# A change to a kernel

A Trainium2 kernel in Tile for eight cores. Each change is traced through the code before it is run; then its result is given, and at the end why.

## The inputs

From the reference program:

~~~python
D_MODEL = 2048
BATCH = 1
SEQ = 256
DEPTH = 1
HEAD_DIM = 128
N_HEAD_SLOTS = 8
DILATED_GROUPS = ((128, 1), (512, 4), (2048, 16))
N_GROUPS = len(DILATED_GROUPS)
ATTN_WIDTH = N_HEAD_SLOTS * HEAD_DIM
POOL_WINDOWS = (2, 4, 8, 16)
N_POOL_GROUPS = len(POOL_WINDOWS)
POOL_WIDTH = D_MODEL // 2
POOL_GROUP = POOL_WIDTH // N_POOL_GROUPS
N_BRANCHES = 2
SPLIT_SIZES = (N_GROUPS * ATTN_WIDTH,
               N_GROUPS * ATTN_WIDTH,
               N_GROUPS * ATTN_WIDTH,
               ATTN_WIDTH,
               POOL_WIDTH,
               POOL_WIDTH,
               N_BRANCHES * D_MODEL)
IN_WIDTH = sum(SPLIT_SIZES)
DEEPNORM_ALPHA = (2.0 * DEPTH) ** 0.25
DEEPNORM_BETA = (8.0 * DEPTH) ** -0.25
LN_EPS = 1e-5
NEG_INF = -1e30
kernel_name = "hybrid_dilated_attn_pool_gated_deepnorm"
_drawn_inputs = setup_float32
def setup_float32(seed: int = 0) -> dict:
    key = jax.random.key(0)
    ks = jax.random.split(key, 11)
    f32 = jnp.float32
    x = jax.random.normal(ks[0], (BATCH, SEQ, D_MODEL), f32)
    w_in = jax.random.normal(ks[1], (DEPTH, D_MODEL, IN_WIDTH), f32) * D_MODEL ** -0.5
    b_gate = jax.random.normal(ks[2], (DEPTH, N_BRANCHES * D_MODEL), f32) * 0.02
    w_pool = jax.random.normal(ks[3], (DEPTH, N_POOL_GROUPS, POOL_GROUP, POOL_GROUP), f32) * POOL_GROUP ** -0.5
    pool_scale = 1.0 + 0.02 * jax.random.normal(ks[4], (DEPTH, POOL_WIDTH), f32)
    w_proj_attn = jax.random.normal(ks[5], (DEPTH, ATTN_WIDTH, D_MODEL), f32) * ATTN_WIDTH ** -0.5 * DEEPNORM_BETA
    w_proj_pool = jax.random.normal(ks[6], (DEPTH, POOL_WIDTH, D_MODEL), f32) * POOL_WIDTH ** -0.5 * DEEPNORM_BETA
    w_out = jax.random.normal(ks[7], (DEPTH, D_MODEL, D_MODEL), f32) * D_MODEL ** -0.5 * DEEPNORM_BETA
    ln_gamma = 1.0 + 0.02 * jax.random.normal(ks[8], (DEPTH, D_MODEL), f32)
    ln_beta = 0.02 * jax.random.normal(ks[9], (DEPTH, D_MODEL), f32)
    return {"x": x, "w_in": w_in, "b_gate": b_gate, "w_pool": w_pool, "pool_scale": pool_scale,
            "w_proj_attn": w_proj_attn, "w_proj_pool": w_proj_pool, "w_out": w_out,
            "ln_gamma": ln_gamma, "ln_beta": ln_beta}
def setup_float32(seed=0):
    import zlib
    import numpy as np
    out = dict(_drawn_inputs(seed))
    spreads = {}
    factors = {'b_gate': 8.0,
     'pool_scale': 8.0,
     'w_proj_attn': 3.109,
     'ln_gamma': 2.862,
     'ln_beta': 2.783}
    for name, (base, spread) in spreads.items():
        noise = np.random.default_rng([zlib.crc32(name.encode()), seed]).standard_normal(out[name].shape)
        drawn = base * np.exp(spread * noise) if base else spread * noise
        out[name] = __import__('jax').numpy.asarray(drawn.astype(out[name].dtype))
    for name, factor in factors.items():
        out[name] = (out[name] * factor).astype(out[name].dtype)
    return out
def setup_inputs():
    return {k: jnp.asarray(v).astype(jnp.bfloat16) for k, v in setup_float32(0).items()}
~~~

## The kernel

This version passes the check below.

~~~python
import concourse.bass as bass
import concourse.tile as tile
from concourse import mybir
from concourse.libnrt import (
    TRN2_NUM_CORES_PER_NODE as NODE,
    PhysicalAddress,
    get_dma_mask_from_physical,
    logical_to_physical_core_id,
)
F32 = mybir.dt.float32
BF16 = mybir.dt.bfloat16
I32 = mybir.dt.int32
ACTF = mybir.ActivationFunctionType
ALU = mybir.AluOpType
AX = mybir.AxisListType
ET = mybir.EngineType
ALPHA = 2.0 ** 0.25
EPS = 1e-5
RES = 2.375
BR = RES / (2 * ALPHA)
SCALE = 128.0 ** -0.5
ALLC = ("core_a", "core_b", "hbm")
def input_shard_spec():
    return {
        "w_pool": (None, ("core_a", "core_b"), None, "hbm"),
        "pool_scale": (None, ALLC),
        "w_proj_attn": (None, None, ALLC),
        "w_proj_pool": (None, None, ALLC),
        "w_out": (None, None, ALLC),
        "ln_gamma": (None, ALLC),
        "ln_beta": (None, ALLC),
    }
def kernel(tc, ins, outs):
    nc = tc.nc
    x, w_in, out = ins["x"], ins["w_in"], outs[0]
    wcol = w_in[0].rearrange("(k p) (n c) -> p k n c", p=128, c=256)
    with (
        tc.sbuf_pool(name="sb", bufs=1) as sb,
        tc.sbuf_pool(name="wp", bufs=4) as wp,
        tc.psum_pool(name="ps", bufs=1) as ps,
        tc.manual_schedule(engines={ET.PE, ET.SP, ET.Activation, ET.Pool, ET.DVE}),
    ):
        def S(shape, dt, name):
            return sb.tile(shape, dt, name=name)
        def P(shape, dt, tag, name):
            return ps.tile(shape, dt, name=name, tag=tag)
        mm = nc.tensor.matmul
        x_sb = [S([128, 2, 256], BF16, f"x{i}") for i in range(2)]
        xT = [S([128, 2, 256], BF16, f"xT{i}") for i in range(2)]
        xq = S([128, 128], BF16, "xq")
        xTq = S([128, 128], BF16, "xTq")
        every_q = S([128, 8, 128], BF16, "every_q")
        xo = S([128, 2, 128], BF16, "xo")
        xTo = S([128, 256], BF16, "xTo")
        every_x = S([128, 8, 256], BF16, "every_x")
        xres = S([128, 2, 256], BF16, "xres")
        wpool = S([128, 2, 128], BF16, "wpool")
        gam = S([128, 256], BF16, "gam")
        bet = S([128, 256], BF16, "bet")
        prm = S([5, 128], BF16, "prm")
        cmf = S([128, 2, 4, 256], BF16, "cmf")
        va = S([128, 2, 2, 128], BF16, "va")
        vb = S([128, 2, 128], BF16, "vb")
        uo = S([128, 4, 128], BF16, "uo")
        every_ya = S([128, 8, 256], BF16, "every_ya")
        every_yp = S([128, 8, 256], BF16, "every_yp")
        every_m = [[S([128, 8, 128], BF16, f"every_m{j}{t}") for t in range(2)] for j in range(2)]
        every_st = [S([128, 8, 6], F32, f"every_st{t}") for t in range(2)]
        every_o = [[S([128, 2, 256], BF16, f"every_o{t}{d}") for d in range(4)] for t in range(2)]
        shared = [every_q, every_x, cmf, va, vb, uo, every_ya, every_yp, *every_m[0], *every_m[1], *every_st, *every_o[0], *every_o[1]]
        ident = S([128, 128], BF16, "ident")
        ones = S([128, 512], BF16, "ones")
        nc.gpsimd.memset(ones[:], 1.0)
        nc.gpsimd.affine_select(ident[:], ones[:, 0:128], [[-1, 128]], ALU.is_equal, 0.0, base=0, channel_multiplier=1)
        def ld_x(eng, i):
            eng.dma_start(out=x_sb[i][:], in_=x[0, :, i * 256:(i + 1) * 256].rearrange("(t p) c -> p t c", p=128))
        def arms(engines):
            for arm in tc.SwitchCoreId(engines, n=4 * NODE):
                phys = [logical_to_physical_core_id(lg, arm.node_id_4 & 1, trn_type="TRN2") for lg in range(NODE)]
                lg = phys.index(arm.pa.phys)
                yield arm, phys, lg, lg % 8
        wdma = nc.sync.dma_start
        w0 = [wp.tile([128, 4, 2, 256] if i == 2 else [128, 2, 4, 256], BF16, name=("cm0", "cm1", "tm0", "cm2")[i], tag="w") for i in range(4)]
        for arm, phys, lg, rank in arms([ET.SP]):
            p_, h_ = divmod(rank, 2)
            c0, cz = h_ * 12 + p_, h_ * 8 + 36 + p_
            ld_x(nc.sync, 0)
            def static_cm(i, w):
                for kk in range(2):
                    wdma(out=w[:, kk, 0:3, :], in_=wcol[:, 2 * i + kk, c0:c0 + 9:4, :])
                wdma(out=w[:, :, 3, :], in_=wcol[:, 2 * i:2 * i + 2, cz, :])
            w = w0[0]
            wdma(out=w[:, 0, 0, :], in_=wcol[:, 0, c0, :])
            wdma(out=w[:, 0, 1:3, :], in_=wcol[:, 0, c0 + 4:c0 + 9:4, :])
            wdma(out=w[:, :, 3, :], in_=wcol[:, 0:2, cz, :])
            ld_x(nc.sync, 1)
            wdma(out=xq[:], in_=x[0, h_ * 128:h_ * 128 + 128, 512 + p_ * 128:640 + p_ * 128])
            wdma(out=w[:, 1, 0:3, :], in_=wcol[:, 1, c0:c0 + 9:4, :])
            static_cm(1, w0[1])
            t0_, dt_ = h_ * 8 + 24 + p_, h_ * 4 + 4
            for kk in range(4):
                wdma(out=w0[2][:, kk], in_=wcol[:, kk, t0_:t0_ + dt_ + 1:dt_, :])
            wdma(out=xo[:], in_=x[0, :, 1024 + rank * 128:1152 + rank * 128].rearrange("(t p) c -> p t c", p=128))
            static_cm(2, w0[3])
        pid = nc.sync.partition_id()
        pair = pid // 2
        hb = pid % 2
        wt = dict(zip((("cm", 0), ("cm", 1), ("tm", 0), ("cm", 2)), w0))
        def ld_cm(i):
            w = wt["cm", i] = wp.tile([128, 2, 4, 256], BF16, name=f"cm{i}", tag="w")
            for kk in range(2):
                wdma(out=w[:, kk, 0:3, :], in_=wcol[:, 2 * i + kk, bass.ds(hb * 12 + pair, 3, step=4), :])
                if kk == 0:
                    wdma(out=w[:, :, 3, :], in_=wcol[:, 2 * i:2 * i + 2, bass.ds(hb * 8 + 36 + pair, 1), :].rearrange("p k n c -> p k (n c)"))
        def ld_tm(i):
            w = wt["tm", i] = wp.tile([128, 4, 2, 256], BF16, name=f"tm{i}", tag="w")
            wdma(out=w[:, :, 0, :], in_=wcol[:, 4 * i:4 * i + 4, bass.ds(hb * 8 + 24 + pair, 1), :].rearrange("p k n c -> p k (n c)"))
            wdma(out=w[:, :, 1, :], in_=wcol[:, 4 * i:4 * i + 4, bass.ds(hb * 12 + 28 + pair, 1), :].rearrange("p k n c -> p k (n c)"))
        def ld_g(i):
            w = wt["g", i] = wp.tile([128, 4, 2, 256], BF16, name=f"g{i}", tag="w")
            return [
                wdma(out=w[:, :, b, :], in_=wcol[:, 4 * i:4 * i + 4, bass.ds(pid + 48 + 8 * b, 1), :].rearrange("p k n c -> p k (n c)"))
                for b in range(2)]
        def ld_p(i):
            w = wt["p", i] = S([128, 8, 256], BF16, "p1") if i == 1 else wp.tile([128, 8, 256], BF16, name=f"p{i}", tag="w")
            src = (ins["w_proj_attn"][0], ins["w_proj_pool"][0], ins["w_out"][0, 0:1024], ins["w_out"][0, 1024:2048])[i]
            v = src.rearrange("(r p) d -> p r d", p=128)
            return [wdma(out=w[:, 4 * h:4 * h + 4, :], in_=v[:, 4 * h:4 * h + 4, :]) for h in range(2)]
        def ld_small():
            for b in range(2):
                wdma(out=prm[2 * b:2 * b + 2, :],
                     in_=ins["b_gate"][0, b * 2048:(b + 1) * 2048].rearrange("(h j c) -> h j c", h=8, c=128)[bass.ds(pid, 1), :, :].rearrange("h j c -> (h j) c"))
            wdma(out=prm[4:5, :], in_=ins["pool_scale"][0:1, :])
            wdma(out=wpool[:], in_=ins["w_pool"][0, 0].rearrange("(a p) d -> p a d", p=128))
            wdma(out=gam[:], in_=ins["ln_gamma"][0].partition_broadcast(128))
            wdma(out=bet[:], in_=ins["ln_beta"][0].partition_broadcast(128))
            wdma(out=xres[:], in_=x[0].rearrange("(t p) (h c) -> p t h c", p=128, h=8)[:, :, bass.ds(pid, 1), :].rearrange("p t h c -> p t (h c)"))
        loads = [(ld_cm, i) for i in range(3, 8)] + [(ld_tm, i) for i in range(1, 4)] + [(ld_small,)] + [(ld_g, i) for i in range(4)] + [(ld_p, i) for i in range(4)]
        def after(dmas, insts):
            for d in dmas:
                for i in insts:
                    tc.add_manual_dep(d.ins, i.ins.name, mybir.DependencyInfo(mybir.DependencyClass.Sync, mybir.DependencyReason.DATA),
                                      reason="keep the DMA queues free for an exchange")
        def load_next():
            nxt = loads.pop(0)
            dmas = nxt[0](*nxt[1:])
            if nxt[0] is ld_small:
                load_next()
            return dmas
        vpid = nc.vector.partition_id()
        Di = S([128, 256], I32, "Di")
        nc.gpsimd.iota(Di[:], [[-1, 256]], base=128, channel_multiplier=1)
        obi = S([128, 256], I32, "obi")
        nc.gpsimd.iota(obi[:], [[1, 256]], base=1, channel_multiplier=0)
        Bi = [S([128, 256], I32, f"Bi{b}") for b in range(2)]
        for b in range(2):
            nc.gpsimd.iota(Bi[b][:], [[1, 256]], base=-128 * b, channel_multiplier=-1)
        epst = S([128, 1], F32, "epst")
        nc.gpsimd.memset(epst[:], EPS * (RES / ALPHA) ** 2)
        w4 = S([128, 4], F32, "w4")
        for g, w in enumerate((2, 4, 8, 16)):
            nc.gpsimd.memset(w4[:, g:g + 1], float(w))
        Df = S([128, 256], F32, "Df")
        mask = S([128, 3, 256], F32, "mask")
        ge = S([128, 256], F32, "ge")
        tmpi = S([128, 256], I32, "tmpi")
        tmpf = S([128, 256], F32, "tmpf")
        wv = S([128, 1], F32, "wv")
        rc = S([128, 256], F32, "rc")
        band = [S([128, 256], BF16, f"band{b}") for b in range(2)]
        Bf = S([128, 256], F32, "Bf")
        b1 = S([128, 256], F32, "b1")
        def const_a():
            nc.vector.tensor_copy(Df[:], Di[:])
            nc.vector.tensor_scalar(ge[:], Df[:], 0.0, None, ALU.is_ge)
            nc.vector.tensor_scalar(tmpf[:], Df[:], 128.0, None, ALU.is_le)
            nc.vector.tensor_tensor(mask[:, 0, :], ge[:], tmpf[:], ALU.mult)
        def const_b(g):
            nc.vector.tensor_scalar(tmpi[:], Di[:], (0, 3, 15)[g], None, ALU.bitwise_and)
            nc.vector.tensor_copy(tmpf[:], tmpi[:])
            nc.vector.scalar_tensor_tensor(mask[:, g, :], tmpf[:], 0.0, ge[:], ALU.is_equal, ALU.mult)
        def const_c():
            nc.vector.tensor_scalar(mask[:], mask[:], 1e30, -1e30, ALU.mult, ALU.add)
            nc.vector.tensor_copy(wv[:], w4[:, bass.ds(vpid // 2, 1)])
            nc.vector.tensor_copy(rc[:], obi[:])
            nc.vector.tensor_scalar(rc[:], rc[:], wv[:], None, ALU.min)
            nc.vector.reciprocal(rc[:], rc[:])
        def const_d(b):
            nc.vector.tensor_copy(Bf[:], Bi[b][:])
            nc.vector.tensor_scalar(b1[:], Bf[:], wv[:], None, ALU.is_lt)
            nc.vector.scalar_tensor_tensor(b1[:], Bf[:], 0.0, b1[:], ALU.is_ge, ALU.mult)
            nc.vector.tensor_tensor(b1[:], b1[:], rc[:], ALU.mult)
            nc.vector.scalar_tensor_tensor(band[b][:], Bf[:], 0.0, b1[:], ALU.is_equal, ALU.subtract)
        consts = [const_a, lambda: const_b(1), lambda: const_b(2), const_c, lambda: const_d(0), lambda: const_d(1)]
        with tc.collective(replica_groups=[list(range(8))], shared_outs=[t[:] for t in shared], sems=12) as cc:
            def bcast(dst, src, k, pat="R p f -> S p R f"):
                inc = cc.remote_dma_broadcast_einops(dst, src, remote_sem=cc.sems[k], repeat=pat)
                cc.wait_inc(cc.sems[k], inc, acquire=[dst])
            def pair_exchange(k, plan, acquire):
                for arm in tc.SwitchCoreId([ET.Pool], n=4 * NODE):
                    phys = [logical_to_physical_core_id(lg, arm.node_id_4 & 1, trn_type="TRN2") for lg in range(NODE)]
                    lg = phys.index(arm.pa.phys)
                    moves = plan(lg % 2)
                    trs, used = [], 0
                    for to_mate, n, src, dst in moves:
                        pd = phys[lg ^ 1] if to_mate else phys[lg]
                        engines = ((1 << n) - 1) << used
                        used += n
                        assert get_dma_mask_from_physical(arm.pa.phys, pd) & engines == engines
                        pa = PhysicalAddress.from_phys(pd)
                        trs.append(bass.RemoteDMATransfer(
                            dma_engine_mask=engines, srcs=[src],
                            dsts=[bass.Dst(dst, rid=pa.rid, pnc=pa.pnc, write_sem=cc.sems[k].sem)],
                            alu_op=bass.HOSTGEN_ALU_COPY))
                    cc.remote_dma_fused(trs)
                cc.wait_inc(cc.sems[k], 16, acquire=acquire)
            pcm = [P([128, 2, 256], F32, f"b{s}", f"pcm{s}") for s in range(4)]
            pwarm = P([128, 512], F32, "b5", "pwarm")
            def xpose(i):
                if i == 0:
                    for kk in range(2):
                        px = P([128, 256], BF16, f"b{6 + kk}", f"px0{kk}")
                        for t in range(2):
                            nc.tensor.transpose(px[:, t * 128:(t + 1) * 128], x_sb[0][:, t, kk * 128:(kk + 1) * 128], ident[:])
                        nc.vector.tensor_copy(xT[0][:, kk, :], px[:])
                    return
                px = P([128, 2, 256], BF16, f"b{6 + i % 2}", f"px{i}")
                for kk in range(2):
                    for t in range(2):
                        nc.tensor.transpose(px[:, kk, t * 128:(t + 1) * 128], x_sb[i][:, t, kk * 128:(kk + 1) * 128], ident[:])
                nc.vector.tensor_copy(xT[i][:], px[:])
            def xTk(k):
                if k < 4:
                    return xT[k // 2][:, k % 2, :]
                if k < 8:
                    return every_q[:, 2 * (k - 4):2 * (k - 4) + 2, :].rearrange("p a b -> p (a b)")
                return every_x[:, k - 8, :]
            def qshare():
                pxq = P([128, 128], BF16, "b6", "pxq")
                nc.tensor.transpose(pxq[:], xq[:], ident[:])
                nc.scalar.copy(xTq[:], pxq[:])
                bcast(every_q[:], xTq[:], 11)
            def xshare():
                pxo = P([128, 256], BF16, "b6", "pxo")
                for t in range(2):
                    nc.tensor.transpose(pxo[:, t * 128:(t + 1) * 128], xo[:, t, :], ident[:])
                nc.vector.tensor_copy(xTo[:], pxo[:])
                bcast(every_x[:], xTo[:], 10)
            def run_consts(n):
                for _ in range(min(n, len(consts))):
                    consts.pop(0)()
            def warm(n, cols):
                for _ in range(n):
                    mm(pwarm[:, 0:cols], ones[:, 0:128], ones[:, 0:cols], start=True, stop=True)
            warm(4, 512)
            xpose(0)
            warm(1, 256)
            nc.scalar.preload_act_table(ACTF.Exp)
            resd = S([128, 128], BF16, "resd")
            nc.scalar.mul(resd[:], ident[:], RES)
            ptm = [P([128, 2, 2, 128], F32, f"b{4 + t}", f"ptm{t}") for t in range(2)]
            def tm_mm(i, ks=range(4)):
                for kk in ks:
                    k = 4 * i + kk
                    for t in range(2):
                        mm(ptm[t][:].rearrange("p a b c -> p (a b c)"), xTk(k)[:, t * 128:(t + 1) * 128],
                           wt["tm", i][:, kk].rearrange("p a b -> p (a b)"), start=(k == 0), stop=(k == 15))
            for i in range(8):
                for kk in range(2):
                    if i == 0 and kk == 1:
                        qshare()
                        xpose(1)
                    for s in range(4):
                        for h in range(2):
                            mm(pcm[s][:, h, :], wt["cm", i][:, kk, s, h * 128:(h + 1) * 128], xTk(2 * i + kk),
                               start=(i == 0 and kk == 0 and h == 0), stop=(i == 7 and kk == 1 and h == 1))
                run_consts(1)
                load_next()
                if i == 1:
                    tm_mm(0)
                    xshare()
                    load_next()
            cms = S([128, 2, 4, 256], BF16, "cms")
            for s in range(4):
                (nc.vector.tensor_copy if s % 2 == 0 else nc.scalar.copy)(cms[:, :, s, :], pcm[s][:])
            pair_exchange(0, lambda h: [
                (True, 8, cms[:, 1 - h].rearrange("p a b -> p (a b)"), cmf[:, h].rearrange("p a b -> p (a b)")),
                (False, 8, cms[:, h].rearrange("p a b -> p (a b)"), cmf[:, h].rearrange("p a b -> p (a b)")),
            ], [cmf[:]])
            tm_mm(1)
            load_next()
            tm_mm(2, range(0, 2))
            s0 = P([128, 3, 128], F32, "b6", "s0")
            for g in range(3):
                mm(s0[:, g, :], cmf[:, 0, g, 0:128], cmf[:, 1, g, 0:128], start=(g == 0), stop=(g == 2))
            s1a = P([128, 2, 256], F32, "b7", "s1a")
            s1b = P([128, 256], F32, "b2", "s1b")
            for g in range(3):
                mm(s1a[:, g, :] if g < 2 else s1b[:], cmf[:, 0, g, 128:256], cmf[:, 1, g, :], start=(g != 1), stop=(g != 0))
            tm_mm(2, range(2, 4))
            load_next()
            tm_mm(3)
            sm1 = S([128, 3, 256], F32, "sm1")
            sm0 = S([128, 3, 128], F32, "sm0")
            mx = S([128, 2], F32, "mx")
            e0 = S([128, 3, 128], BF16, "e0")
            e1 = S([128, 3, 256], BF16, "e1")
            den = S([128, 2], F32, "den")
            rden = S([128, 2], F32, "rden")
            nc.vector.scalar_tensor_tensor(sm0[:], s0[:], SCALE, mask[:, :, 128:256], ALU.mult, ALU.add)
            nc.vector.tensor_reduce(mx[:, 0:1], sm0[:], AX.XY, ALU.max, negate=True)
            nc.scalar.activation(e0[:], sm0[:], ACTF.Exp, bias=mx[:, 0:1], accum_out=den[:, 0:1])
            nc.vector.scalar_tensor_tensor(sm1[:, 0:2, :], s1a[:], SCALE, mask[:, 0:2, :], ALU.mult, ALU.add)
            nc.vector.scalar_tensor_tensor(sm1[:, 2, :], s1b[:], SCALE, mask[:, 2, :], ALU.mult, ALU.add)
            nc.vector.tensor_reduce(mx[:, 1:2], sm1[:], AX.XY, ALU.max, negate=True)
            nc.scalar.activation(e1[:], sm1[:], ACTF.Exp, bias=mx[:, 1:2], accum_out=den[:, 1:2])
            nc.vector.reciprocal(rden[:, 0:1], den[:, 0:1])
            nc.vector.tensor_scalar(e0[:], e0[:], rden[:, 0:1], None, ALU.mult)
            tms = [S([128, 2, 2, 128], BF16, f"tms{i}") for i in range(2)]
            tms_copies = [(nc.vector.tensor_copy if t == 0 else nc.scalar.copy)(tms[i][:, :, t, :], ptm[t][:, i]) for i in range(2) for t in range(2)]
            after(load_next(), tms_copies[2:])
            def flat(ap):
                return ap.rearrange("p a b -> p (a b)")
            def plan_tm(h):
                moves = []
                for m in (True, False):
                    moves.append((m, 3 if h else 4, flat(tms[0][:, 1 - h if m else h]), flat(va[:, h])))
                    if h == 0:
                        moves.append((m, 4, flat(tms[1][:, 1 - h if m else h]), flat(vb[:])))
                    else:
                        moves.append((m, 5, tms[1][:].rearrange("p h t c -> p (h t c)"), flat(uo[:])))
                return moves
            pair_exchange(1, plan_tm, [va[:], vb[:], uo[:]])
            nc.vector.reciprocal(rden[:, 1:2], den[:, 1:2])
            nc.vector.tensor_scalar(e1[:], e1[:], rden[:, 1:2], None, ALU.mult)
            tz = S([128, 2, 256], F32, "tz")
            nc.scalar.activation(tz[:], cmf[:, :, 3, :], ACTF.Tanh, scale=0.5)
            sz = S([128, 2, 256], F32, "sz")
            nc.vector.scalar_tensor_tensor(sz[:], tz[:], 1.0, cmf[:, :, 3, :], ALU.add, ALU.mult)
            pg = [P([128, 2, 256], F32, f"b{j}", f"pg{j}") for j in range(2)]
            def gate_mm(ks):
                for k in ks:
                    if k in (4, 10, 12):
                        load_next()
                    for j in range(2):
                        for b in range(2):
                            mm(pg[j][:, b, :], wt["g", k // 4][:, k % 4, b, j * 128:(j + 1) * 128], xTk(k),
                               start=(k == 0 and b == 0), stop=(k == 15 and b == 1))
            gate_mm(range(0, 4))
            pt0 = P([128, 3, 256], BF16, "b2", "pt0")
            pt1 = P([128, 3, 128], BF16, "b3", "pt1")
            for g in range(3):
                nc.tensor.transpose(pt0[:, g, 0:128], e0[:, g, :], ident[:])
            for g in range(3):
                nc.tensor.transpose(pt0[:, g, 128:256], e1[:, g, 0:128], ident[:])
                nc.tensor.transpose(pt1[:, g, :], e1[:, g, 128:256], ident[:])
            at0 = S([128, 3, 256], BF16, "at0")
            at1 = S([128, 3, 128], BF16, "at1")
            nc.vector.tensor_copy(at0[:], pt0[:])
            nc.scalar.copy(at1[:], pt1[:])
            pprm = P([128, 8], BF16, "b6", "pprm")
            nc.tensor.transpose(pprm[:, 0:5], prm[:], ident[0:5, 0:5])
            hprm = S([128, 5], F32, "hprm")
            nc.vector.tensor_scalar(hprm[:], pprm[:, 0:5], 0.5, None, ALU.mult)
            gate_mm(range(4, 6))
            pp = P([128, 2, 256], F32, "b4", "pp")
            for a in range(2):
                mm(pp[:, a, :], uo[:, 2 * a, :], band[0][:], start=(a == 0), stop=False)
                mm(pp[:, a, 128:256], uo[:, 2 * a + 1, :], band[1][:, 128:256], start=False, stop=(a == 1))
            pk = S([128, 2, 256], BF16, "pk")
            nc.scalar.mul(pk[:], pp[:], -BR)
            po = P([128, 256], F32, "b5", "po")
            vs = (va[:, 0], vb[:], va[:, 1])
            for g in range(3):
                mm(po[:], vs[g][:, 0, :], at0[:, g, :], start=(g == 0), stop=False)
            for g in range(3):
                mm(po[:, 128:256], vs[g][:, 1, :], at1[:, g, :], start=False, stop=(g == 2))
            ya = S([128, 256], BF16, "ya")
            nc.vector.scalar_tensor_tensor(ya[:], po[:], 0.5 * BR, sz[:, 0, :], ALU.mult, ALU.mult)
            gate_mm(range(6, 8))
            py = P([128, 256], F32, "b7", "py")
            for a in range(2):
                mm(py[:], wpool[:, a, :], pk[:, a, :], start=(a == 0), stop=(a == 1))
            yp = S([128, 256], BF16, "yp")
            yp_op = nc.vector.scalar_tensor_tensor(yp[:], py[:], hprm[:, 4:5], sz[:, 1, :], ALU.mult, ALU.mult)
            bcast(every_ya[:], ya[:], 2)
            bcast(every_yp[:], yp[:], 3)
            after(load_next(), [yp_op])
            gate_mm(range(8, 12))
            gate_mm(range(12, 16))
            assert not loads
            tg = [S([128, 2, 256], F32, f"tg{j}") for j in range(2)]
            for j in range(2):
                for b in range(2):
                    nc.scalar.activation(tg[j][:, b, :], pg[j][:, b, :], ACTF.Tanh, bias=hprm[:, 2 * b + j:2 * b + j + 1], scale=0.5)
            nc.scalar.preload_act_table(ACTF.Sqrt)
            pa = [[P([128, 128], F32, (("b5", "b6"), ("b0", "b5"))[t][j], f"pa{j}{t}") for t in range(2)] for j in range(2)]
            pb = [[P([128, 128], F32, (("b7", "b2"), ("b1", "b7"))[t][j], f"pb{j}{t}") for t in range(2)] for j in range(2)]
            ma = [[S([128, 128], F32, f"ma{j}{t}") for t in range(2)] for j in range(2)]
            mb = [[S([128, 128], F32, f"mb{j}{t}") for t in range(2)] for j in range(2)]
            mg = [[S([128, 128], BF16, f"mg{j}{t}") for t in range(2)] for j in range(2)]
            po2 = [P([128, 256], F32, f"b{3 + t}", f"pout{t}") for t in range(2)]
            for t in range(2):
                mm(po2[t][:], resd[:], xres[:, t, :], start=True, stop=False)
            for t in range(2):
                tk = slice(t * 128, (t + 1) * 128)
                for j in range(2):
                    for r in range(8):
                        mm(pa[j][t][:], wt["p", 0][:, r, j * 128:(j + 1) * 128], every_ya[:, r, tk], start=(r == 0), stop=(r == 7))
                    nc.vector.scalar_tensor_tensor(ma[j][t][:], tg[j][:, 0, tk], 1.0, pa[j][t][:], ALU.add, ALU.mult)
                    for r in range(8):
                        mm(pb[j][t][:], wt["p", 1][:, r, j * 128:(j + 1) * 128], every_yp[:, r, tk], start=(r == 0), stop=(r == 7))
                    nc.vector.scalar_tensor_tensor(mb[j][t][:], tg[j][:, 1, tk], 1.0, pb[j][t][:], ALU.add, ALU.mult)
                    nc.vector.tensor_tensor(mg[j][t][:], mb[j][t][:], ma[j][t][:], ALU.add)
                    bcast(every_m[j][t][:], mg[j][t][:], 4 + 2 * j + t)
            y = [S([128, 256], F32, f"y{t}") for t in range(2)]
            st6 = [S([128, 6], F32, f"st6{t}") for t in range(2)]
            mv = [S([128, 2], F32, f"mv{t}") for t in range(2)]
            rs = [S([128, 1], F32, f"rs{t}") for t in range(2)]
            yb = [S([128, 256], BF16, f"yb{t}") for t in range(2)]
            for t in range(2):
                for j in range(2):
                    for r in range(8):
                        row = 2 * r + j
                        mm(po2[t][:], every_m[j][t][:, r, :], wt["p", 2 + row // 8][:, row % 8, :],
                           start=False, stop=(j == 1 and r == 7))
            def stats(t):
                nc.vector.bn_stats(st6[t][:], po2[t][:])
                bcast(every_st[t][:], st6[t][:], 8 + t)
            def aggr(t):
                nc.vector.bn_aggr(mv[t][:], every_st[t][:].rearrange("p a b -> p (a b)"))
                nc.scalar.activation(rs[t][:], mv[t][:, 1:2], ACTF.Sqrt, bias=epst[:])
            def center(t):
                nc.vector.scalar_tensor_tensor(y[t][:], po2[t][:], mv[t][:, 0:1], gam[:], ALU.subtract, ALU.mult)
            def recip(t):
                nc.vector.reciprocal(rs[t][:], rs[t][:])
            def finish(t):
                nc.vector.scalar_tensor_tensor(yb[t][:], y[t][:], rs[t][:], bet[:], ALU.mult, ALU.add)
            stats(0)
            aggr(0)
            center(0)
            recip(0)
            for arm, phys, lg, rank in arms([ET.Pool, ET.DVE, ET.Activation]):
                pd = phys[lg - rank]
                d, r = divmod(rank, 2)
                pa_ = PhysicalAddress.from_phys(pd)
                def send(t):
                    cc.remote_dma_fused([bass.RemoteDMATransfer(
                        dma_engine_mask=get_dma_mask_from_physical(arm.pa.phys, pd), srcs=[yb[t][:]],
                        dsts=[bass.Dst(every_o[t][d][:, r, :], rid=pa_.rid, pnc=pa_.pnc, write_sem=cc.sems[4 * t + d].sem)],
                        alu_op=bass.HOSTGEN_ALU_COPY)])
                stats(1)
                finish(0)
                send(0)
                aggr(1)
                center(1)
                recip(1)
                finish(1)
                send(1)
                if rank == 0:
                    for t in range(2):
                        for dd in range(4):
                            total = sum(bin(get_dma_mask_from_physical(phys[lg + 2 * dd + i], pd)).count("1") for i in range(2))
                            cc.wait_inc(cc.sems[4 * t + dd], total, acquire=[every_o[t][dd][:]])
            for arm in tc.SwitchCoreId([ET.SP, ET.Activation], n=4 * NODE):
                phys = [logical_to_physical_core_id(lg, arm.node_id_4 & 1, trn_type="TRN2") for lg in range(NODE)]
                if phys.index(arm.pa.phys) % 8 == 0:
                    for t in range(2):
                        for d in range(4):
                            (nc.sync if d % 2 == 0 else nc.scalar).dma_start(
                                out=out[0, t * 128:(t + 1) * 128, d * 512:(d + 1) * 512],
                                in_=every_o[t][d][:].rearrange("p a b -> p (a b)"))
~~~

## The check

Each version is built for the chip and then run in the instruction-level simulator with its race detector on. The run must end, and the outputs must be finite and agree with the reference within bounds. A version can fail by a data race, a semaphore race, a deadlock, NaN or inf, wrong values, a read of memory that it has not written, or a refusal by the build. The simulator fills memory that was never written with NaN and refuses most reads of bytes that still belong to an earlier tile. Tile gives a tile its slot at its first write; tiles of one tag take their slots in the order in which the code first writes them, while other ready work may be reordered; a deadlock over slots is found when the kernel is built.

## Change 1, to the kernel above

~~~diff
--- before.py
+++ after.py
@@ -50,9 +50,9 @@
         xq = S([128, 128], BF16, "xq")
         xTq = S([128, 128], BF16, "xTq")
         every_q = S([128, 8, 128], BF16, "every_q")
-        xo = S([128, 2, 128], BF16, "xo")
+        xo = S([128, 256], BF16, "xo")
         xTo = S([128, 256], BF16, "xTo")
-        every_x = S([128, 8, 256], BF16, "every_x")
+        every_x = S([128, 8, 2, 128], BF16, "every_x")
         xres = S([128, 2, 256], BF16, "xres")
         wpool = S([128, 2, 128], BF16, "wpool")
         gam = S([128, 256], BF16, "gam")
@@ -100,7 +100,7 @@
             t0_, dt_ = h_ * 8 + 24 + p_, h_ * 4 + 4
             for kk in range(4):
                 wdma(out=w0[2][:, kk], in_=wcol[:, kk, t0_:t0_ + dt_ + 1:dt_, :])
-            wdma(out=xo[:], in_=x[0, :, 1024 + rank * 128:1152 + rank * 128].rearrange("(t p) c -> p t c", p=128))
+            wdma(out=xo[:], in_=x[0, h_ * 128:h_ * 128 + 128, 1024 + p_ * 256:1280 + p_ * 256])
             static_cm(2, w0[3])
         pid = nc.sync.partition_id()
         pair = pid // 2
@@ -192,7 +192,7 @@
             nc.vector.tensor_tensor(b1[:], b1[:], rc[:], ALU.mult)
             nc.vector.scalar_tensor_tensor(band[b][:], Bf[:], 0.0, b1[:], ALU.is_equal, ALU.subtract)
         consts = [const_a, lambda: const_b(1), lambda: const_b(2), const_c, lambda: const_d(0), lambda: const_d(1)]
-        with tc.collective(replica_groups=[list(range(8))], shared_outs=[t[:] for t in shared], sems=12) as cc:
+        with tc.collective(replica_groups=[list(range(8))], shared_outs=[t[:] for t in shared], sems=9) as cc:
             def bcast(dst, src, k, pat="R p f -> S p R f"):
                 inc = cc.remote_dma_broadcast_einops(dst, src, remote_sem=cc.sems[k], repeat=pat)
                 cc.wait_inc(cc.sems[k], inc, acquire=[dst])
@@ -234,18 +234,21 @@
                     return xT[k // 2][:, k % 2, :]
                 if k < 8:
                     return every_q[:, 2 * (k - 4):2 * (k - 4) + 2, :].rearrange("p a b -> p (a b)")
-                return every_x[:, k - 8, :]
+                p, kk = divmod(k - 8, 2)
+                return every_x[:, 2 * p:2 * p + 2, kk, :]
+            def xTt(k, t):
+                return every_x[:, k // 2 * 2 - 8 + t, k % 2, :] if k >= 8 else xTk(k)[:, t * 128:(t + 1) * 128]
             def qshare():
                 pxq = P([128, 128], BF16, "b6", "pxq")
                 nc.tensor.transpose(pxq[:], xq[:], ident[:])
                 nc.scalar.copy(xTq[:], pxq[:])
-                bcast(every_q[:], xTq[:], 11)
+                bcast(every_q[:], xTq[:], 0)
             def xshare():
                 pxo = P([128, 256], BF16, "b6", "pxo")
-                for t in range(2):
-                    nc.tensor.transpose(pxo[:, t * 128:(t + 1) * 128], xo[:, t, :], ident[:])
+                for kk in range(2):
+                    nc.tensor.transpose(pxo[:, kk * 128:(kk + 1) * 128], xo[:, kk * 128:(kk + 1) * 128], ident[:])
                 nc.vector.tensor_copy(xTo[:], pxo[:])
-                bcast(every_x[:], xTo[:], 10)
+                bcast(every_x[:].rearrange("p r k t -> p r (k t)"), xTo[:], 1)
             def run_consts(n):
                 for _ in range(min(n, len(consts))):
                     consts.pop(0)()
@@ -263,7 +266,7 @@
                 for kk in ks:
                     k = 4 * i + kk
                     for t in range(2):
-                        mm(ptm[t][:].rearrange("p a b c -> p (a b c)"), xTk(k)[:, t * 128:(t + 1) * 128],
+                        mm(ptm[t][:].rearrange("p a b c -> p (a b c)"), xTt(k, t),
                            wt["tm", i][:, kk].rearrange("p a b -> p (a b)"), start=(k == 0), stop=(k == 15))
             for i in range(8):
                 for kk in range(2):
@@ -283,7 +286,7 @@
             cms = S([128, 2, 4, 256], BF16, "cms")
             for s in range(4):
                 (nc.vector.tensor_copy if s % 2 == 0 else nc.scalar.copy)(cms[:, :, s, :], pcm[s][:])
-            pair_exchange(0, lambda h: [
+            pair_exchange(2, lambda h: [
                 (True, 8, cms[:, 1 - h].rearrange("p a b -> p (a b)"), cmf[:, h].rearrange("p a b -> p (a b)")),
                 (False, 8, cms[:, h].rearrange("p a b -> p (a b)"), cmf[:, h].rearrange("p a b -> p (a b)")),
             ], [cmf[:]])
@@ -330,7 +333,7 @@
                     else:
                         moves.append((m, 5, tms[1][:].rearrange("p h t c -> p (h t c)"), flat(uo[:])))
                 return moves
-            pair_exchange(1, plan_tm, [va[:], vb[:], uo[:]])
+            pair_exchange(3, plan_tm, [va[:], vb[:], uo[:]])
             nc.vector.reciprocal(rden[:, 1:2], den[:, 1:2])
             nc.vector.tensor_scalar(e1[:], e1[:], rden[:, 1:2], None, ALU.mult)
             tz = S([128, 2, 256], F32, "tz")
@@ -365,8 +368,9 @@
             gate_mm(range(4, 6))
             pp = P([128, 2, 256], F32, "b4", "pp")
             for a in range(2):
-                mm(pp[:, a, :], uo[:, 2 * a, :], band[0][:], start=(a == 0), stop=False)
-                mm(pp[:, a, 128:256], uo[:, 2 * a + 1, :], band[1][:, 128:256], start=False, stop=(a == 1))
+                mm(pp[:, a, 0:128], uo[:, 2 * a, :], band[0][:, 0:128], start=(a == 0), stop=False)
+                mm(pp[:, a, 128:256], uo[:, 2 * a + 1, :], band[1][:, 128:256], start=False, stop=False)
+                mm(pp[:, a, 128:144], uo[:, 2 * a, :], band[0][:, 128:144], start=False, stop=(a == 1))
             pk = S([128, 2, 256], BF16, "pk")
             nc.scalar.mul(pk[:], pp[:], -BR)
             po = P([128, 256], F32, "b5", "po")
@@ -383,8 +387,8 @@
                 mm(py[:], wpool[:, a, :], pk[:, a, :], start=(a == 0), stop=(a == 1))
             yp = S([128, 256], BF16, "yp")
             yp_op = nc.vector.scalar_tensor_tensor(yp[:], py[:], hprm[:, 4:5], sz[:, 1, :], ALU.mult, ALU.mult)
-            bcast(every_ya[:], ya[:], 2)
-            bcast(every_yp[:], yp[:], 3)
+            bcast(every_ya[:], ya[:], 4)
+            bcast(every_yp[:], yp[:], 5)
             after(load_next(), [yp_op])
             gate_mm(range(8, 12))
             gate_mm(range(12, 16))
@@ -412,7 +416,7 @@
                         mm(pb[j][t][:], wt["p", 1][:, r, j * 128:(j + 1) * 128], every_yp[:, r, tk], start=(r == 0), stop=(r == 7))
                     nc.vector.scalar_tensor_tensor(mb[j][t][:], tg[j][:, 1, tk], 1.0, pb[j][t][:], ALU.add, ALU.mult)
                     nc.vector.tensor_tensor(mg[j][t][:], mb[j][t][:], ma[j][t][:], ALU.add)
-                    bcast(every_m[j][t][:], mg[j][t][:], 4 + 2 * j + t)
+                    bcast(every_m[j][t][:], mg[j][t][:], (0, 1, 6, 7)[2 * t + j])
             y = [S([128, 256], F32, f"y{t}") for t in range(2)]
             st6 = [S([128, 6], F32, f"st6{t}") for t in range(2)]
             mv = [S([128, 2], F32, f"mv{t}") for t in range(2)]
@@ -426,7 +430,7 @@
                            start=False, stop=(j == 1 and r == 7))
             def stats(t):
                 nc.vector.bn_stats(st6[t][:], po2[t][:])
-                bcast(every_st[t][:], st6[t][:], 8 + t)
+                bcast(every_st[t][:], st6[t][:], 4 + 4 * t)
             def aggr(t):
                 nc.vector.bn_aggr(mv[t][:], every_st[t][:].rearrange("p a b -> p (a b)"))
                 nc.scalar.activation(rs[t][:], mv[t][:, 1:2], ACTF.Sqrt, bias=epst[:])
@@ -436,10 +440,6 @@
                 nc.vector.reciprocal(rs[t][:], rs[t][:])
             def finish(t):
                 nc.vector.scalar_tensor_tensor(yb[t][:], y[t][:], rs[t][:], bet[:], ALU.mult, ALU.add)
-            stats(0)
-            aggr(0)
-            center(0)
-            recip(0)
             for arm, phys, lg, rank in arms([ET.Pool, ET.DVE, ET.Activation]):
                 pd = phys[lg - rank]
                 d, r = divmod(rank, 2)
@@ -449,6 +449,10 @@
                         dma_engine_mask=get_dma_mask_from_physical(arm.pa.phys, pd), srcs=[yb[t][:]],
                         dsts=[bass.Dst(every_o[t][d][:, r, :], rid=pa_.rid, pnc=pa_.pnc, write_sem=cc.sems[4 * t + d].sem)],
                         alu_op=bass.HOSTGEN_ALU_COPY)])
+                stats(0)
+                aggr(0)
+                center(0)
+                recip(0)
                 stats(1)
                 finish(0)
                 send(0)
@@ -466,7 +470,7 @@
                 phys = [logical_to_physical_core_id(lg, arm.node_id_4 & 1, trn_type="TRN2") for lg in range(NODE)]
                 if phys.index(arm.pa.phys) % 8 == 0:
                     for t in range(2):
-                        for d in range(4):
-                            (nc.sync if d % 2 == 0 else nc.scalar).dma_start(
+                        for d in ((0, 1, 2, 3), (0, 2, 1, 3))[t]:
+                            (nc.sync if d in ((0, 2), (0, 3))[t] else nc.scalar).dma_start(
                                 out=out[0, t * 128:(t + 1) * 128, d * 512:(d + 1) * 512],
                                 in_=every_o[t][d][:].rearrange("p a b -> p (a b)"))
~~~

### Trace

1. Hunks in order.
 - `xo` becomes [128,256] and `every_x` [128,8,2,128]; the byte counts are unchanged.
 - The `xo` load takes 128 tokens by 256 channels per rank.
 - `sems=12` becomes 9.
 - `xTk` for k>=8 returns a [128,2,128] view; `xTt` is new; `qshare` uses sem 0; `xshare` transposes by channel chunk and uses sem 1.
 - `tm_mm` uses `xTt`.
 - The pair exchanges move to sems 2 and 3.
 - The `pp` matmuls (bank b4) are split into three column ranges.
 - ya and yp move to sems 4 and 5; every_m to (0,1,6,7)[2t+j]; stats to 4+4t.
 - The four t=0 calls move into the arms on Pool, DVE and Activation.
 - The final output DMAs are reordered over two queues.

2. `xo` load. rank = 2p_+h_. Rank 0 loads tokens 0:128, channels 1024:1280; rank 5 (p_=2, h_=1) loads tokens 128:256, channels 1536:1792; rank 7 ends at 1792+256 = 2048, inside D_MODEL. The source [128,256] matches the new tile, so the load stays in bounds.

3. `xshare`. For kk=0,1, `xo[:, kk*128:(kk+1)*128]` is transposed into the same columns of `pxo`, so xTo column kk*128+t holds channel chunk kk, token t. The destination `every_x[:].rearrange("p r k t -> p r (k t)")` is [128,8,256] and contiguous, the shape the old broadcast had. After it, every_x[:, r, kk, :] is chunk 8+2(r//2)+kk, token half r%2. The acquire names that same whole view, so all 2048 elements per partition are covered.

4. Does `xTk` name the right rows? k=8: p=0, kk=0, slabs 0:2, tokens 0..255 in order. k=11: p=1, kk=1, slabs 2:4. k=15: p=3, kk=1, slabs 6:8. The weight rows are k*128 = 1024+p*256+kk*128, which agree. `xTt`: k=8 gives slab 0+t; k=11 gives 10-8+t = 2+t with kk=1; k=15 gives 14-8+t = 6+t. For k<8 it slices the old 2-D view. All indices agree.

5. Is a [128,2,128] moving operand legal against a [128,256] output? It covers 256 elements per partition, partitions on dim 0, inner run 128 contiguous, at most 512 columns. The Trainium skill takes partitions from dim 0 and reads later dims as element steps, and both steps stay inside the tensor's row. Nothing printed shows a builder demand for equal ranks. The old flattening of `every_q` still serves the `[:, t*128:...]` slice in `xTt`. No printed line refuses it; a small risk stays.

6. `pp`. Band 0 has value (B==0) - (0<=B<w)*rc with B = t-s, s<=127, w<=16, so its last nonzero column is 127+15 = 142. Columns 144:256 are exact zeros, and dropping them loses nothing. Are the accumulate bits right? a=0: `pp[:,0,0:128]` with start clears the bank's bits and writes. `pp[:,0,128:256]`, start False, finds clear bits and overwrites. `pp[:,0,128:144]` finds set bits and adds. a=1: columns 256:384 overwrite, 384:512 overwrite, 384:400 add. Every one of the 512 columns is written before `nc.scalar.mul(pk[:], pp[:], -BR)`, and there is only one start in the bank. The values equal the old ones.

7. Semaphore 0: q, then every_m[0][0], then final t=0 d=0 at rank 0. Can a fast core's second increment arrive while a slow core R still waits for q? A sender issues every_m[0][0] after `mg`, whose matmuls read every_ya from all eight ranks. R's ya needs po, at0, cmf, cms and so all of pcm, whose k=4..7 matmuls on R consumed every_q after the wait. So R's q wait comes first. The third use, `send(0)`, needs `rs[0]`, hence every_st[0] from rank 0, hence rank 0's po2[0], hence both its every_m[.][0] waits. The order holds at each reuse.

8. Semaphore 1: x, every_m[1][0], final d=1. The x wait precedes R's pcm at k=8..15, and then the chain of step 7 applies. Sems 2 and 3: pair exchanges, then final d=2,3 at rank 0. cmf, va, vb and uo all feed rank 0's ya and yp, which precede every core's every_m. Both are ordered.

9. Semaphore 4 has three uses: ya, stats(0), final t=1 d=0. Second use: a sender's bn_stats(po2[0]) needs every_m[0][0] from every R, and R's mg[0][0] needs pa[0][0] over every_ya, so R's ya wait has passed. Third use: ranks 0 and 1 issue `send(1)` after `aggr(1)`, which needs rank 0's stats(1). Could rank 0 send stats(1) before its own stats(0) wait on sem 4? In the arm the order is `stats(0) aggr(0) center(0) recip(0) stats(1)`. bn_aggr(0) sits ahead of bn_stats(1) on DVE, which is in the manual schedule. The skill calls that queue strict FIFO. Were the wait on Pool instead, it would still stand before the stats(1) broadcast. Either place closes it.

10. Semaphore 5: yp, then final t=1 d=1; rank 0's stats(1) lies after its pb matmuls. Sems 6 and 7: every_m[0][1] and every_m[1][1], then final d=2,3 of t=1; rank 0's po2[1] needs both before stats(1). Sem 8: stats(1) alone. The highest index is 8 and `sems=9`, so the list is long enough.

11. Moving the t=0 calls into the arms. bn_stats, bn_aggr, `center` and `recip` are DVE, the Sqrt is Activation, the broadcast is Pool; all three engines are in the `arms` list. Every arm runs them once, and nothing between the old and new place reads rs[0] or y[0]. Does a wait on a reused semaphore inside an arm count wrongly? stats(1) already waited in every arm, and rank 0 arms already waited there on sems used before. How `wait_inc` keeps its count is left out.

12. Can the move deadlock? The arm's first need is po2[0], at most also po2[1], both written by PE from every_m outside the arms. No every_m broadcast depends on an arm, so entry is always reached. Across cores, each sends stats(0) before waiting for it.

13. Output DMAs. t=0 takes d=0,1,2,3, sync for 0 and 2. t=1 takes 0,2,1,3, sync for 0 and 3, scalar for 2 and 1. Each of the eight blocks is stored once, from bytes acquired by rank 0's waits.

14. Weighing. No fault was found. The riskiest new access is the third use of sem 4, closed by `aggr(0)` standing before `stats(1)` in each arm. The residual doubts are the 3-D moving operand and the unseen wait accounting. The forecast is that the version passes.

Verdict before the run: it passes the check (chance of passing: 86 in 100).

### Result

The version passed the check.

## Why change 1 passed

A near version failed with a semaphore race:

~~~text
concourse.bass_interp.WorkerRaceCondition: Worker process crashed during simulation: 1 (exit code 1)
[cut]
~~~

From that version to this one:

~~~diff
--- before.py
+++ after.py
@@ -193,5 +193,5 @@
             nc.vector.scalar_tensor_tensor(band[b][:], Bf[:], 0.0, b1[:], ALU.is_equal, ALU.subtract)
         consts = [const_a, lambda: const_b(1), lambda: const_b(2), const_c, lambda: const_d(0), lambda: const_d(1)]
-        with tc.collective(replica_groups=[list(range(8))], shared_outs=[t[:] for t in shared], sems=8) as cc:
+        with tc.collective(replica_groups=[list(range(8))], shared_outs=[t[:] for t in shared], sems=9) as cc:
             def bcast(dst, src, k, pat="R p f -> S p R f"):
                 inc = cc.remote_dma_broadcast_einops(dst, src, remote_sem=cc.sems[k], repeat=pat)
@@ -417,5 +417,5 @@
                     nc.vector.scalar_tensor_tensor(mb[j][t][:], tg[j][:, 1, tk], 1.0, pb[j][t][:], ALU.add, ALU.mult)
                     nc.vector.tensor_tensor(mg[j][t][:], mb[j][t][:], ma[j][t][:], ALU.add)
-                    bcast(every_m[j][t][:], mg[j][t][:], (6, 7, 0, 1)[2 * t + j])
+                    bcast(every_m[j][t][:], mg[j][t][:], (0, 1, 6, 7)[2 * t + j])
             y = [S([128, 256], F32, f"y{t}") for t in range(2)]
             st6 = [S([128, 6], F32, f"st6{t}") for t in range(2)]
@@ -431,5 +431,5 @@
             def stats(t):
                 nc.vector.bn_stats(st6[t][:], po2[t][:])
-                bcast(every_st[t][:], st6[t][:], 4 + t)
+                bcast(every_st[t][:], st6[t][:], 4 + 4 * t)
             def aggr(t):
                 nc.vector.bn_aggr(mv[t][:], every_st[t][:].rearrange("p a b -> p (a b)"))
~~~

The hardest place is a slot on which rank 0 gains two counts close together. A sender's final increment must be ordered after rank 0's earlier wait on that slot, or after the increments which that wait counted. Receiving data from every peer does not show that rank 0 has received it too. `cc.wait_inc` here only declares a count and holds no engine; rank 0's later reads and writes of the acquired buffer wait for it.

In this version `(0, 1, 6, 7)[2 * t + j]` puts the t=0 `every_m` on 0 and 1. `send(0)` needs rank 0's `stats(0)`, which follows its reads of both. The t=1 ones, on 6 and 7, lie before rank 0's `stats(1)`, which `send(1)` needs. `4 + 4 * t` gives `stats(1)` slot 8 alone, and slot 4 is safe because `aggr(0)` precedes `stats(1)`.

The near version put the t=1 `every_m` on 0 and 1, and `send(0)` on ranks 1 to 3, which adds to those slots at rank 0, needs none of rank 0's reads of them. It also put `stats(1)` on 5. There ranks 2 and 3 add their final t=1 block once they hold all statistics, though rank 0 may still lack some. Its message names no pair, but the two versions differ only in their slots, and the other changed uses are ordered, so the race is one of these two or both. The rule comes from the settled semantics of remote increments.

On a chip. No chip run of this version is shown, and a pass in the simulator leaves that open.

The trace in hindsight. The forecast was right. Steps 7, 9 and 10 decided it: each ties a reused slot to a rank 0 read that must come before the later send. Step 7's chain through `rs[0]`, `every_st[0]` and rank 0's `po2[0]` is what the near version lacked for slots 0 and 1. Step 10's "Sem 8: stats(1) alone" covers the other pair.

Step 11 rested on left-out lines for the count that `wait_inc` keeps. That is now settled: it declares a count and holds no engine. The pass also settles step 5's doubt about the [128,2,128] moving operand for this build.

To carry over. When a change packs several broadcasts and final sends onto fewer semaphore slots, check for each reuse that the later sender depends on something the receiver emits after its own read of the earlier data, or that its increment is otherwise ordered after the receiver's wait or after the increments which that wait counted. Data that all peers sent to the sender does not prove that the receiver got theirs.
